# A change to a kernel

A Trainium2 kernel in Tile for eight cores. Each change is traced through the code before it is run; then its result is given, and at the end why.

## The inputs

From the reference program:

~~~python
D_MODEL = 1024
BATCH = 1
SEQ = 256
DEPTH = 1
N_HEADS = 16
HEAD_DIM = D_MODEL // N_HEADS
D_FF = ((8 * D_MODEL // 3 + 255) // 256) * 256
CONV_WIDTH = 3
N_MIXERS = 2
MOBA_BLOCK = 256
MOBA_TOPK = 3
MOBA_QCHUNK = 32
SB_QBLOCK = 128
REL_BUCKETS = 32
REL_MAX_DIST = 128
NORM_EPS = 1e-6
NEG = -1e30
kernel_name = "moba_stickbreaking_convffn_hybrid"
_drawn_inputs = setup_float32
def setup_float32(seed: int = 0) -> dict:
    key = jax.random.key(0)
    ks = jax.random.split(key, 12)
    D, F = D_MODEL, D_FF
    f32 = jnp.float32
    return {
        "x": jax.random.normal(ks[0], (BATCH, SEQ, D), f32),
        "attn_norm": 1.0 + 0.02 * jax.random.normal(ks[1], (DEPTH, D), f32),
        "w_qkv": jax.random.normal(ks[2], (DEPTH, D, 3 * D), f32) * D ** -0.5,
        "w_o": jax.random.normal(ks[3], (DEPTH, D, D), f32) * D ** -0.5,
        "rel_bias": 0.5 * jax.random.normal(ks[4], (N_HEADS, REL_BUCKETS), f32),
        "ffn_norm": 1.0 + 0.02 * jax.random.normal(ks[5], (DEPTH, D), f32),
        "w_up": jax.random.normal(ks[6], (DEPTH, D, 2 * F), f32) * D ** -0.5,
        "conv_w": jax.random.normal(ks[7], (DEPTH, CONV_WIDTH, 2 * F), f32) * CONV_WIDTH ** -0.5,
        "conv_b": 0.02 * jax.random.normal(ks[8], (DEPTH, 2 * F), f32),
        "w_down": jax.random.normal(ks[9], (DEPTH, F, D), f32) * F ** -0.5,
        "final_norm": 1.0 + 0.02 * jax.random.normal(ks[10], (D,), f32),
    }
def setup_float32(seed=0):
    import zlib
    import numpy as np
    out = dict(_drawn_inputs(seed))
    spreads = {}
    factors = {'attn_norm': 7.05, 'ffn_norm': 3.673, 'conv_b': 3.938, 'final_norm': 2.917}
    for name, (base, spread) in spreads.items():
        noise = np.random.default_rng([zlib.crc32(name.encode()), seed]).standard_normal(out[name].shape)
        drawn = base * np.exp(spread * noise) if base else spread * noise
        out[name] = __import__('jax').numpy.asarray(drawn.astype(out[name].dtype))
    for name, factor in factors.items():
        out[name] = (out[name] * factor).astype(out[name].dtype)
    return out
def setup_inputs():
    return {k: jnp.asarray(v).astype(jnp.bfloat16) for k, v in setup_float32(0).items()}
~~~

## The kernel

This version passes the check below.

~~~python
import math
import ml_dtypes
import numpy as np
import concourse.bass as bass
from concourse import mybir
BF = mybir.dt.bfloat16
F32 = mybir.dt.float32
ACT = mybir.ActivationFunctionType
ALU = mybir.AluOpType
AX = mybir.AxisListType
RG = [list(range(8))]
EPS = 1e-6
NEG = -1e30
F = 2816
FC = 352
MT = [(0, 128), (128, 128), (256, 96)]
def input_shard_spec():
    eight = ("core_a", "core_b", "hbm")
    return {
        "w_o": (None, None, eight),
        "rel_bias": (eight, None),
        "w_down": (None, eight, None),
    }
def _bucket(n):
    n = max(n, 0)
    if n < 16:
        return n
    v = 16 + int(np.float32(np.log(np.float32(n) / np.float32(16)) / np.float32(math.log(8.0))) * np.float32(16))
    return min(v, 31)
F16 = mybir.dt.float16
WOFF = 67
def _consts():
    ident = np.eye(128, dtype=np.float32)
    win = np.zeros((128, 128 + WOFF), np.float32)
    for p in range(128):
        win[p, WOFF + 4 * (p % 16)] = 1.0
    g = np.zeros((128, 128), np.float32)
    for a in range(128):
        g[a, 4 * (a // 4) : 4 * (a // 4) + 4] = 1.0
    c = np.concatenate([ident[::-1], g, win], axis=1)
    er = np.zeros((128, 15 * 128), np.float32)
    er[:, 7 * 128 : 8 * 128] = ident
    oh = np.zeros((33, 384), np.float32)
    for j in range(383):
        dist = 255 - j
        oh[_bucket(dist) if dist >= 0 else 32, j] = 1.0
    bf = ml_dtypes.bfloat16
    return ident.astype(bf), c.astype(bf), er.astype(bf), oh.astype(bf)
def kernel(tc, ins, outs):
    nc = tc.nc
    out = outs[0]
    id_np, c_np, er_np, oh_np = _consts()
    id_d = nc.inline_tensor(id_np, name="id_const")
    c_d = nc.inline_tensor(c_np, name="c_const")
    er_d = nc.inline_tensor(er_np, name="er_const")
    oh_d = nc.inline_tensor(oh_np, name="oh_const")
    scratch = nc.dram_tensor("bias_scratch", [2, 384], BF)
    ET = mybir.EngineType
    with (
        tc.sbuf_pool(name="sb", bufs=1) as sb,
        tc.psum_pool(name="ps", bufs=4) as psp,
        tc.manual_schedule(engines={ET.PE, ET.Activation, ET.SP}),
    ):
        def pr(shape, dt=F32):
            return psp.tile(shape, dt, name="bank_r", tag="r")
        def po(shape, dt=F32):
            return psp.tile(shape, dt, name="bank_o", tag="o")
        relT = sb.tile([33, 2], BF, name="relT")
        nc.vector.memset(relT[32:33, :], NEG)
        nc.scalar.dma_start(out=relT[0:32, :], in_=ins["rel_bias"].rearrange("h b -> b h"))
        xt = sb.tile([128, 2, 1024], BF, name="xt")
        xv = ins["x"][0].rearrange("(t p) d -> t p d", p=128)
        nc.sync.dma_start(out=xt[:, 0, :], in_=xv[0])
        oh = sb.tile([33, 384], BF, name="oh")
        nc.scalar.dma_start(out=oh[:], in_=oh_d[:, :])
        idt = sb.tile([128, 128], BF, name="idt")
        nc.scalar.dma_start(out=idt[:], in_=id_d[:, :])
        ident = idt[:]
        nrm = sb.tile([16, 128], BF, name="nrm")
        nc.scalar.dma_start(out=nrm[0:8, :], in_=ins["attn_norm"][0].rearrange("(k p) -> k p", p=128))
        nc.scalar.dma_start(out=nrm[8:16, :], in_=ins["ffn_norm"][0].rearrange("(k p) -> k p", p=128))
        nc.sync.dma_start(out=xt[:, 1, :], in_=xv[1])
        pid = nc.sync.partition_id()
        wq = sb.tile([128, 3, 8, 128], BF, name="wq")
        wqv = ins["w_qkv"][0].rearrange("(k p) (j n) -> p k j n", p=128, j=3)
        for j in (1, 0, 2):
            nc.sync.dma_start(out=wq[:, j], in_=wqv[:, :, j, bass.ds(pid * 128, 128)])
        cst = sb.tile([128, 256 + 128 + WOFF], BF, name="cst")
        nc.sync.dma_start(out=cst[:], in_=c_d[:, :])
        flip = cst[:, 0:128]
        gmat = cst[:, 128:256]
        win = cst[:, 256:]
        xs = sb.tile([128, 2, 128], BF, name="xs")
        nc.sync.dma_start(
            out=xs[:], in_=ins["x"][0].rearrange("(t p) d -> p t d", p=128)[:, :, bass.ds(pid * 128, 128)]
        )
        wo = sb.tile([128, 8, 128], BF, name="wo")
        nc.sync.dma_start(out=wo[:], in_=ins["w_o"][0].rearrange("(p k) n -> p k n", k=8))
        wu = sb.tile([128, 8, 2, FC], BF, name="wu")
        wuv = ins["w_up"][0].rearrange("(k p) (s f) -> p k s f", p=128, s=2)
        for kk in range(2):
            for s in range(2):
                ks = slice(4 * kk, 4 * kk + 4)
                nc.sync.dma_start(out=wu[:, ks, s, :], in_=wuv[:, ks, s, bass.ds(pid * FC, FC)])
        cw = sb.tile([8, FC], BF, name="cw")
        nc.sync.dma_start(
            out=cw[0:6, :],
            in_=ins["conv_w"][0].rearrange("j (s f) -> j s f", s=2)[:, :, bass.ds(pid * FC, FC)],
        )
        nc.sync.dma_start(
            out=cw[6:8, :], in_=ins["conv_b"][0].rearrange("(s f) -> s f", s=2)[:, bass.ds(pid * FC, FC)]
        )
        er = sb.tile([128, 1024], BF, name="er")
        nc.sync.dma_start(out=er[:], in_=er_d[:, bass.ds((7 - pid) * 128, 1024)])
        wd = sb.tile([128, 3, 1024], BF, name="wd")
        for m, (m0, ml) in enumerate(MT):
            nc.sync.dma_start(out=wd[:ml, m, :], in_=ins["w_down"][0][m0 : m0 + ml, :])
        gf = sb.tile([128, 256], BF, name="gf")
        fn = ins["final_norm"][:]
        nc.sync.dma_start(out=gf[:], in_=bass.AP(fn.tensor, 0, [[0, 32], [256, 4], [1, 256]]))
        zr = sb.tile([128, 512], BF, name="zr")
        nc.vector.memset(zr[:], 0.0)
        ones = sb.tile([128, 128], BF, name="ones")
        nc.vector.memset(ones[:], 1.0)
        def warm(n, cols=512):
            p = po([128, 512])
            for _ in range(n):
                nc.tensor.matmul(p[:, :cols], ones[:], zr[:, :cols], start=True, stop=True)
        nc.scalar.preload_act_table_set("natural_log_exp_and_others")
        onesf = sb.tile([128, 128], F32, name="onesf")
        nc.vector.memset(onesf[:], 1.0)
        epst = sb.tile([128, 1], F32, name="epst")
        nc.vector.memset(epst[:], EPS)
        vz = sb.tile([128, 2, 256], BF, name="vz")
        nc.gpsimd.memset(vz[:], 0.0)
        kz = sb.tile([128, 2, 256], F16, name="kz")
        nc.gpsimd.memset(kz[:], 0.0)
        warm(5)
        pb = pr([2, 384])
        nc.tensor.matmul(pb[:], relT[:], oh[:], start=True, stop=True)
        bv = sb.tile([2, 384], BF, name="bv")
        nc.vector.tensor_copy(bv[:], pb[:])
        nc.scalar.dma_start(out=scratch[:, :], in_=bv[:])
        band = sb.tile([128, 2, 256], BF, name="band")
        skew = bass.AP(scratch[:, :].tensor, 0, [[1, 128], [384, 2], [1, 256]])
        nc.scalar.dma_start(out=band[:], in_=skew)
        pn = pr([128, 16], BF)
        nc.tensor.transpose(pn[:], nrm[:], ident[0:16, 0:16])
        gT = sb.tile([128, 16], F32, name="gT")
        nc.vector.tensor_copy(gT[:], pn[:])
        gB = sb.tile([128, 8, 128], BF, name="gB")
        nc.gpsimd.tensor_copy(gB[:], gT[:, 0:8].unsqueeze(2).to_broadcast([128, 8, 128]))
        ssq = sb.tile([128, 2], F32, name="ssq")
        sq = sb.tile([128, 2, 1024], BF, name="sq")
        xT = sb.tile([128, 8, 256], BF, name="xT")
        for t in range(2):
            nc.scalar.activation(sq[:, t, :], xt[:, t, :], ACT.Square, accum_out=ssq[:, t : t + 1])
            px = pr([128, 8, 128], BF)
            for k in range(8):
                nc.tensor.transpose(px[:, k, :], xt[:, t, k * 128 : (k + 1) * 128], ident)
            nc.vector.tensor_copy(xT[:, 0:4, t * 128 : (t + 1) * 128], px[:, 0:4])
            nc.vector.tensor_copy(xT[:, 4:8, t * 128 : (t + 1) * 128], px[:, 4:8])
        lnm = sb.tile([128, 2], F32, name="lnm")
        rs1 = sb.tile([128, 2], F32, name="rs1")
        nc.scalar.activation(lnm[:], ssq[:], ACT.Ln, bias=epst[:], scale=1.0 / 1024)
        nc.scalar.activation(rs1[:], lnm[:], ACT.Exp, scale=-0.5)
        dgf = sb.tile([128, 2, 128], F32, name="dgf")
        for t in range(2):
            nc.vector.tensor_scalar(dgf[:, t, :], ident, rs1[:, t : t + 1], None, ALU.mult)
        wg = sb.tile([128, 3, 8, 128], F16, name="wg")
        for j in (1, 0, 2):
            nc.vector.tensor_tensor(wg[:, j], wq[:, j], gB[:], ALU.mult)
        pk = po([128, 256])
        for k in range(8):
            nc.tensor.matmul(pk[:], wg[:, 1, k], xT[:, k, :], start=k == 0, stop=k == 7)
        prb = pr([128, 256])
        for t in range(2):
            nc.tensor.matmul(prb[:, t * 128 : (t + 1) * 128], onesf[:], dgf[:, t, :], start=True, stop=True)
        rsB = sb.tile([128, 256], F32, name="rsB")
        nc.vector.tensor_copy(rsB[:], prb[:])
        for h in range(2):
            hs = slice(64 * h, 64 * h + 64)
            nc.vector.tensor_tensor(kz[hs, h, :], pk[hs, :], rsB[hs, :], ALU.mult)
        pq = po([128, 256])
        for k in range(8):
            nc.tensor.matmul(pq[:], wg[:, 0, k], xT[:, k, :], start=k == 0, stop=k == 7)
        qT = sb.tile([128, 256], F16, name="qT")
        nc.vector.scalar_tensor_tensor(qT[:], pq[:], 0.125, rsB[:], ALU.mult, ALU.mult)
        s0 = pr([128, 2, 128])
        s1 = pr([128, 2, 256])
        nc.tensor.matmul(s0[:], flip, band[:, :, 128:256], start=True, stop=False)
        nc.tensor.matmul(s1[:], flip, band[:], start=True, stop=False)
        nc.tensor.matmul(s0[:], qT[:, 0:128], kz[:, :, 0:128], start=False, stop=True)
        nc.tensor.matmul(s1[:], qT[:, 128:256], kz[:], start=False, stop=True)
        pv = po([128, 2, 128])
        for t in range(2):
            for k in range(8):
                nc.tensor.matmul(
                    pv[:, t, :], xT[:, k, t * 128 : (t + 1) * 128], wg[:, 2, k], start=k == 0, stop=k == 7
                )
        P0 = sb.tile([128, 2, 128], BF, name="P0")
        P1 = sb.tile([128, 2, 256], BF, name="P1")
        nmx = sb.tile([128, 2, 2], F32, name="nmx")
        sm = sb.tile([128, 2, 2], F32, name="sm")
        rc = sb.tile([128, 2, 2], F32, name="rc")
        sS, sP = (s0, s1), (P0, P1)
        for t in range(2):
            nc.vector.tensor_reduce(nmx[:, t, :], sS[t][:], AX.X, ALU.max, negate=True)
            for h in range(2):
                nc.scalar.activation(
                    sP[t][:, h, :], sS[t][:, h, :], ACT.Exp, bias=nmx[:, t, h : h + 1], accum_out=sm[:, t, h : h + 1]
                )
            nc.vector.reciprocal(rc[:, t, :], sm[:, t, :])
            for h in range(2):
                nc.vector.tensor_scalar(sP[t][:, h, :], sP[t][:, h, :], rc[:, t, h : h + 1], None, ALU.mult)
        for t in range(2):
            vd = vz[:, t, :]
            vdst = bass.AP(vd.tensor, vd.offset, [vd.ap[0], [192, 2], [1, 64]])
            nc.scalar.activation(vdst, pv[:, t].rearrange("p (h c) -> p h c", h=2), ACT.Copy, scale=rs1[:, t : t + 1])
        PT0 = sb.tile([128, 2, 128], BF, name="PT0")
        PT1 = sb.tile([128, 2, 2, 128], BF, name="PT1")
        oT = sb.tile([128, 256], BF, name="oT")
        p0 = pr([128, 2, 128], BF)
        for h in range(2):
            nc.tensor.transpose(p0[:, h, :], P0[:, h, :], ident)
        nc.vector.tensor_copy(PT0[:], p0[:])
        p1 = pr([128, 2, 2, 128], BF)
        for h in range(2):
            for kt in range(2):
                nc.tensor.transpose(p1[:, h, kt, :], P1[:, h, kt * 128 : (kt + 1) * 128], ident)
        o0 = po([128, 128])
        for h in range(2):
            nc.tensor.matmul(o0[:], vz[:, 0, h * 128 : h * 128 + 128], PT0[:, h, :], start=h == 0, stop=h == 1)
        nc.vector.tensor_copy(PT1[:], p1[:])
        nc.scalar.copy(oT[:, 0:128], o0[:])
        o1 = po([128, 128])
        for n, (kt, h) in enumerate([(0, 0), (0, 1), (1, 0), (1, 1)]):
            nc.tensor.matmul(o1[:], vz[:, kt, h * 128 : h * 128 + 128], PT1[:, h, kt, :], start=n == 0, stop=n == 3)
        nc.vector.tensor_copy(oT[:, 128:256], o1[:])
        og = sb.tile([128, 8, 256], BF, name="og")
        with tc.collective(replica_groups=RG, shared_outs=[og[:]], sems=1) as cc:
            inc = cc.remote_dma_broadcast_einops(
                og[:], oT[:], remote_sem=cc.sems[0], repeat="R (a k) f -> S (R a) k f", sizes={"k": 8}
            )
            cc.wait_inc(cc.sems[0], inc, acquire=[og[:]])
        cwT = sb.tile([128, 3, 8], F32, name="cwT")
        pc = pr([128, 3, 8], BF)
        for m, (m0, ml) in enumerate(MT):
            nc.tensor.transpose(pc[:ml, m, :], cw[:, m0 : m0 + ml], ident[0:8, 0:8])
        for m, (m0, ml) in enumerate(MT):
            nc.vector.tensor_copy(cwT[:ml, m, :], pc[:ml, m, :])
        for k in range(8):
            w2 = wu[:, k].rearrange("p s f -> p (s f)")
            nc.vector.tensor_scalar(w2, w2, gT[:, 8 + k : 9 + k], None, ALU.mult)
        dg = sb.tile([128, 3, 6, 128], BF, name="dg")
        for m, (m0, ml) in enumerate(MT):
            for j in range(6):
                nc.gpsimd.tensor_scalar(dg[:ml, m, j, :ml], ident[:ml, :ml], cwT[:ml, m, j : j + 1], None, ALU.mult)
        ph = pr([128, 256])
        for t in range(2):
            nc.tensor.matmul(
                ph[:, t * 128 : (t + 1) * 128], xs[:, t, :], ident, start=t == 0, stop=False, skip_group_check=True
            )
        warm(6)
        for k in range(8):
            nc.tensor.matmul(ph[:], wo[:, k, :], og[:, k, :], start=False, stop=k == 7, skip_group_check=True)
        hT = sb.tile([128, 256], BF, name="hT")
        nc.vector.tensor_copy(hT[:], ph[:])
        hg = sb.tile([128, 8, 256], BF, name="hg")
        with tc.collective(replica_groups=RG, shared_outs=[hg[:]], sems=1) as cc:
            inc = cc.remote_dma_broadcast_einops(hg[:], hT[:], remote_sem=cc.sems[0], repeat="R p f -> S p R f")
            cc.wait_inc(cc.sems[0], inc, acquire=[hg[:]])
        def perm_in(ap):
            return ap.rearrange("f (s t p) -> f t s p", s=8, t=2)
        def perm_out(ap):
            return ap.rearrange("f (t s p) -> f t s p", s=8, t=2)
        hP = sb.tile([128, 256], BF, name="hP")
        for t in range(2):
            nc.vector.tensor_copy(perm_out(hP[:])[:, t], perm_in(hT[:])[:, t])
        warm(2)
        pd = {}
        for t in range(2):
            for hf in range(2):
                p = pd[t, hf] = po([128, 512])
                nc.tensor.matmul(
                    p[:], hP[:, t * 128 : t * 128 + 128], er[:, hf * 512 : hf * 512 + 512], start=True, stop=False
                )
        hsq = sb.tile([128, 8, 256], BF, name="hsq")
        nc.vector.tensor_tensor(hsq[:, 0:4], hg[:, 0:4], hg[:, 0:4], ALU.mult)
        nc.vector.tensor_tensor(hsq[:, 4:8], hg[:, 4:8], hg[:, 4:8], ALU.mult)
        pu = {}
        def up(m, s):
            m0, ml = MT[m]
            p = pu[m, s] = pr([128, 256])
            for k in range(8):
                nc.tensor.matmul(p[:ml, :], wu[:, k, s, m0 : m0 + ml], hg[:, k, :], start=k == 0, stop=k == 7)
        uS = sb.tile([128, 6, 258], BF, name="uS")
        nc.gpsimd.memset(uS[:, :, 0:2], 0.0)
        aT = sb.tile([128, 3, 256], BF, name="aT")
        sg = sb.tile([128, 3, 256], BF, name="sg")
        rs2 = sb.tile([128, 256], F32, name="rs2")
        ln2 = sb.tile([128, 256], F32, name="ln2")
        def evac(m, s):
            m0, ml = MT[m]
            nc.vector.tensor_tensor(uS[:ml, 2 * m + s, 2:258], pu[m, s][:ml, :], rs2[:ml, :], ALU.mult)
        pcs = {}
        def conv(m, s):
            m0, ml = MT[m]
            u = uS[:ml, 2 * m + s, :]
            p = pcs[m, s] = pr([128, 256])
            for j in range(3):
                nc.tensor.matmul(p[:ml, :], dg[:ml, m, 2 * j + s, :ml], u[:, j : j + 256], start=j == 0, stop=j == 2)
        def act(m):
            m0, ml = MT[m]
            nc.scalar.activation(sg[:ml, m, :], pcs[m, 0][:ml, :], ACT.Silu, bias=cwT[:ml, m, 6:7])
            for t in range(2):
                nc.vector.scalar_tensor_tensor(
                    perm_out(aT[:ml, m, :])[:, t],
                    perm_in(pcs[m, 1][:ml, :])[:, t],
                    cwT[:ml, m, 7:8],
                    perm_in(sg[:ml, m, :])[:, t],
                    ALU.add,
                    ALU.mult,
                )
        up(0, 0)
        p2 = pr([128, 256])
        for k in range(8):
            nc.tensor.matmul(p2[:], ones[:], hsq[:, k, :], start=k == 0, stop=k == 7)
        nc.scalar.activation(ln2[:], p2[:], ACT.Ln, bias=epst[:], scale=1.0 / 1024)
        nc.scalar.activation(rs2[:], ln2[:], ACT.Exp, scale=-0.5)
        nc.scalar.preload_act_table(ACT.Silu)
        up(0, 1)
        evac(0, 0)
        evac(0, 1)
        up(1, 0)
        evac(1, 0)
        conv(0, 0)
        conv(0, 1)
        act(0)
        up(1, 1)
        evac(1, 1)
        up(2, 0)
        evac(2, 0)
        conv(1, 0)
        conv(1, 1)
        act(1)
        up(2, 1)
        evac(2, 1)
        def down(m, t, hf):
            m0, ml = MT[m]
            nc.tensor.matmul(
                pd[t, hf][:],
                aT[:ml, m, t * 128 : t * 128 + 128],
                wd[:ml, m, hf * 512 : hf * 512 + 512],
                start=False,
                stop=m == 2,
            )
        for t in range(2):
            for hf in range(2):
                down(0, t, hf)
        conv(2, 0)
        conv(2, 1)
        act(2)
        nc.scalar.preload_act_table_set("natural_log_exp_and_others")
        for t in range(2):
            for hf in range(2):
                down(1, t, hf)
        pz = pr([128, 256])
        dS = [sb.tile([128, 1024], BF, name=f"dS{t}") for t in range(2)]
        rv = [sb.tile([128, 1024], BF, name=f"rv{t}") for t in range(2)]
        for t in range(2):
            for hf in range(2):
                cs = slice(hf * 512, hf * 512 + 512)
                down(2, t, hf)
                if hf == 0:
                    nc.vector.tensor_copy(dS[t][:, cs], pd[t, hf][:])
                else:
                    nc.scalar.copy(dS[t][:, cs], pd[t, hf][:])
        with tc.collective(replica_groups=RG, shared_outs=[rv[0][:], rv[1][:]], sems=2) as cc:
            incs = [
                cc.remote_dma_broadcast_einops(
                    rv[t][:], dS[t][:], remote_sem=cc.sems[t], rearrange="R (S p) c -> S (R p) c"
                )
                for t in range(2)
            ]
            for t in range(2):
                cc.wait_inc(cc.sems[t], incs[t], acquire=[rv[t][:]])
        gmf = sb.tile([128, 128], F32, name="gmf")
        nc.gpsimd.tensor_copy(gmf[:], gmat)
        warm(5)
        for t in range(2):
            for q in range(4):
                o = WOFF - (64 * t + q)
                nc.tensor.matmul(
                    pz[:], win[:, o : o + 128], rv[t][:, q * 256 : (q + 1) * 256],
                    start=t + q == 0, stop=t + q == 4,
                )
        zs = sb.tile([128, 256], BF, name="zs")
        sz = sb.tile([128, 1], F32, name="sz")
        nc.scalar.activation(zs[:], pz[:], ACT.Square, accum_out=sz[:])
        pg = pr([128, 1])
        nc.tensor.matmul(pg[:], gmf[:], sz[:], start=True, stop=True)
        ln3 = sb.tile([128, 1], F32, name="ln3")
        rs3 = sb.tile([128, 1], F32, name="rs3")
        nc.scalar.activation(ln3[:], pg[:], ACT.Ln, bias=epst[:], scale=1.0 / 1024)
        nc.scalar.activation(rs3[:], ln3[:], ACT.Exp, scale=-0.5)
        fo = sb.tile([128, 256], BF, name="fo")
        nc.vector.scalar_tensor_tensor(fo[:], pz[:], rs3[:], gf[:], ALU.mult, ALU.mult)
        fg = sb.tile([128, 8, 256], BF, name="fg")
        with tc.collective(replica_groups=RG, shared_outs=[fg[:]], sems=1) as cc:
            inc = cc.remote_dma_broadcast_einops(fg[:], fo[:], remote_sem=cc.sems[0], repeat="R p f -> S p R f")
            cc.wait_inc(cc.sems[0], inc, acquire=[fg[:]])
        nc.sync.dma_start(out=out[0].rearrange("(r x) (q n) -> (x q) r n", r=8, q=4), in_=fg[:])
~~~

## The check

Each version is built for the chip and then run in the instruction-level simulator with its race detector on. The run must end, and the outputs must be finite and agree with the reference within bounds. A version can fail by a data race, a semaphore race, a deadlock, NaN or inf, wrong values, a read of memory that it has not written, or a refusal by the build. The simulator fills memory that was never written with NaN and refuses most reads of bytes that still belong to an earlier tile. Tile gives a tile its slot at its first write; tiles of one tag take their slots in the order in which the code first writes them, while other ready work may be reordered; a deadlock over slots is found when the kernel is built.

## Change 1, to the kernel above

~~~diff
--- before.py
+++ after.py
@@ -38,48 +38,43 @@
     for a in range(128):
         g[a, 4 * (a // 4) : 4 * (a // 4) + 4] = 1.0
     c = np.concatenate([ident[::-1], g, win], axis=1)
-    er = np.zeros((128, 15 * 128), np.float32)
-    er[:, 7 * 128 : 8 * 128] = ident
     oh = np.zeros((33, 384), np.float32)
     for j in range(383):
         dist = 255 - j
         oh[_bucket(dist) if dist >= 0 else 32, j] = 1.0
     bf = ml_dtypes.bfloat16
-    return ident.astype(bf), c.astype(bf), er.astype(bf), oh.astype(bf)
+    return ident.astype(bf), c.astype(bf), oh.astype(bf)
 def kernel(tc, ins, outs):
     nc = tc.nc
     out = outs[0]
-    id_np, c_np, er_np, oh_np = _consts()
+    id_np, c_np, oh_np = _consts()
     id_d = nc.inline_tensor(id_np, name="id_const")
     c_d = nc.inline_tensor(c_np, name="c_const")
-    er_d = nc.inline_tensor(er_np, name="er_const")
     oh_d = nc.inline_tensor(oh_np, name="oh_const")
-    scratch = nc.dram_tensor("bias_scratch", [2, 384], BF)
     ET = mybir.EngineType
     with (
         tc.sbuf_pool(name="sb", bufs=1) as sb,
         tc.psum_pool(name="ps", bufs=4) as psp,
-        tc.manual_schedule(engines={ET.PE, ET.Activation, ET.SP}),
+        tc.manual_schedule(engines={ET.PE, ET.Activation, ET.SP, ET.DVE}),
     ):
         def pr(shape, dt=F32):
             return psp.tile(shape, dt, name="bank_r", tag="r")
         def po(shape, dt=F32):
             return psp.tile(shape, dt, name="bank_o", tag="o")
-        relT = sb.tile([33, 2], BF, name="relT")
-        nc.vector.memset(relT[32:33, :], NEG)
-        nc.scalar.dma_start(out=relT[0:32, :], in_=ins["rel_bias"].rearrange("h b -> b h"))
         xt = sb.tile([128, 2, 1024], BF, name="xt")
         xv = ins["x"][0].rearrange("(t p) d -> t p d", p=128)
-        nc.sync.dma_start(out=xt[:, 0, :], in_=xv[0])
-        oh = sb.tile([33, 384], BF, name="oh")
-        nc.scalar.dma_start(out=oh[:], in_=oh_d[:, :])
+        nc.scalar.dma_start(out=xt[:, 0, :], in_=xv[0])
         idt = sb.tile([128, 128], BF, name="idt")
         nc.scalar.dma_start(out=idt[:], in_=id_d[:, :])
         ident = idt[:]
-        nrm = sb.tile([16, 128], BF, name="nrm")
-        nc.scalar.dma_start(out=nrm[0:8, :], in_=ins["attn_norm"][0].rearrange("(k p) -> k p", p=128))
-        nc.scalar.dma_start(out=nrm[8:16, :], in_=ins["ffn_norm"][0].rearrange("(k p) -> k p", p=128))
-        nc.sync.dma_start(out=xt[:, 1, :], in_=xv[1])
+        nrm = sb.tile([8, 128], BF, name="nrm")
+        nc.scalar.dma_start(out=nrm[:], in_=ins["attn_norm"][0].rearrange("(k p) -> k p", p=128))
+        nc.scalar.dma_start(out=xt[:, 1, :], in_=xv[1])
+        relT = sb.tile([33, 2], BF, name="relT")
+        nc.vector.memset(relT[32:33, :], NEG)
+        nc.gpsimd.dma_start(out=relT[0:32, :], in_=ins["rel_bias"].rearrange("h b -> b h"))
+        oh = sb.tile([33, 384], BF, name="oh")
+        nc.gpsimd.dma_start(out=oh[:], in_=oh_d[:, :])
         pid = nc.sync.partition_id()
         wq = sb.tile([128, 3, 8, 128], BF, name="wq")
         wqv = ins["w_qkv"][0].rearrange("(k p) (j n) -> p k j n", p=128, j=3)
@@ -90,18 +85,6 @@
         flip = cst[:, 0:128]
         gmat = cst[:, 128:256]
         win = cst[:, 256:]
-        xs = sb.tile([128, 2, 128], BF, name="xs")
-        nc.sync.dma_start(
-            out=xs[:], in_=ins["x"][0].rearrange("(t p) d -> p t d", p=128)[:, :, bass.ds(pid * 128, 128)]
-        )
-        wo = sb.tile([128, 8, 128], BF, name="wo")
-        nc.sync.dma_start(out=wo[:], in_=ins["w_o"][0].rearrange("(p k) n -> p k n", k=8))
-        wu = sb.tile([128, 8, 2, FC], BF, name="wu")
-        wuv = ins["w_up"][0].rearrange("(k p) (s f) -> p k s f", p=128, s=2)
-        for kk in range(2):
-            for s in range(2):
-                ks = slice(4 * kk, 4 * kk + 4)
-                nc.sync.dma_start(out=wu[:, ks, s, :], in_=wuv[:, ks, s, bass.ds(pid * FC, FC)])
         cw = sb.tile([8, FC], BF, name="cw")
         nc.sync.dma_start(
             out=cw[0:6, :],
@@ -110,20 +93,30 @@
         nc.sync.dma_start(
             out=cw[6:8, :], in_=ins["conv_b"][0].rearrange("(s f) -> s f", s=2)[:, bass.ds(pid * FC, FC)]
         )
+        xs = sb.tile([128, 2, 128], BF, name="xs")
+        nc.sync.dma_start(
+            out=xs[:], in_=ins["x"][0].rearrange("(t p) d -> p t d", p=128)[:, :, bass.ds(pid * 128, 128)]
+        )
+        g2b = sb.tile([128, 1], BF, name="g2b")
+        nc.sync.dma_start(out=g2b[:], in_=ins["ffn_norm"][0, bass.ds(pid * 128, 128)].rearrange("(p o) -> p o", o=1))
+        wo = sb.tile([128, 8, 128], BF, name="wo")
+        nc.sync.dma_start(out=wo[:], in_=ins["w_o"][0].rearrange("(p k) n -> p k n", k=8))
         er = sb.tile([128, 1024], BF, name="er")
-        nc.sync.dma_start(out=er[:], in_=er_d[:, bass.ds((7 - pid) * 128, 1024)])
-        wd = sb.tile([128, 3, 1024], BF, name="wd")
-        for m, (m0, ml) in enumerate(MT):
-            nc.sync.dma_start(out=wd[:ml, m, :], in_=ins["w_down"][0][m0 : m0 + ml, :])
-        gf = sb.tile([128, 256], BF, name="gf")
-        fn = ins["final_norm"][:]
-        nc.sync.dma_start(out=gf[:], in_=bass.AP(fn.tensor, 0, [[0, 32], [256, 4], [1, 256]]))
+        nc.gpsimd.memset(er[:], 0.0)
+        nc.sync.dma_start(out=er[:, bass.ds(pid * 128, 128)], in_=id_d[:, :])
+        wu = [sb.tile([128, 4, 2, FC], BF, name=f"wu{kk}") for kk in range(2)]
+        wuv = ins["w_up"][0].rearrange("(k p) (s f) -> p k s f", p=128, s=2)
+        def load_wu(kk, s):
+            ks = slice(4 * kk, 4 * kk + 4)
+            nc.sync.dma_start(out=wu[kk][:, :, s, :], in_=wuv[:, ks, s, bass.ds(pid * FC, FC)])
+        for s in range(2):
+            load_wu(0, s)
         zr = sb.tile([128, 512], BF, name="zr")
         nc.vector.memset(zr[:], 0.0)
         ones = sb.tile([128, 128], BF, name="ones")
         nc.vector.memset(ones[:], 1.0)
-        def warm(n, cols=512):
-            p = po([128, 512])
+        def warm(n, cols=512, pool=po):
+            p = pool([128, 512])
             for _ in range(n):
                 nc.tensor.matmul(p[:, :cols], ones[:], zr[:, :cols], start=True, stop=True)
         nc.scalar.preload_act_table_set("natural_log_exp_and_others")
@@ -135,31 +128,41 @@
         nc.gpsimd.memset(vz[:], 0.0)
         kz = sb.tile([128, 2, 256], F16, name="kz")
         nc.gpsimd.memset(kz[:], 0.0)
-        warm(5)
+        sg8 = sb.tile([128, 256], F32, name="sg8")
+        nc.gpsimd.memset(sg8[:], 0.0)
+        uS = sb.tile([128, 6, 258], BF, name="uS")
+        nc.gpsimd.memset(uS[:, :, 0:2], 0.0)
+        warm(6)
+        pn = pr([128, 8], BF)
+        nc.tensor.transpose(pn[:], nrm[:], ident[0:8, 0:8])
+        gT = sb.tile([128, 8], F32, name="gT")
+        nc.vector.tensor_copy(gT[:], pn[:])
+        ssq = sb.tile([128, 2], F32, name="ssq")
+        sq = sb.tile([128, 2, 1024], BF, name="sq")
+        xT = sb.tile([128, 8, 256], F16, name="xT")
+        def xpose(t):
+            nc.scalar.activation(sq[:, t, :], xt[:, t, :], ACT.Square, accum_out=ssq[:, t : t + 1])
+            px = pr([128, 8, 128], BF)
+            for k in range(8):
+                nc.tensor.transpose(px[:, k, :], xt[:, t, k * 128 : (k + 1) * 128], ident)
+            for k0 in (0, 4):
+                nc.vector.tensor_tensor(
+                    xT[:, k0 : k0 + 4, t * 128 : (t + 1) * 128],
+                    px[:, k0 : k0 + 4],
+                    gT[:, k0 : k0 + 4].unsqueeze(2).to_broadcast([128, 4, 128]),
+                    ALU.mult,
+                )
+        xpose(0)
         pb = pr([2, 384])
         nc.tensor.matmul(pb[:], relT[:], oh[:], start=True, stop=True)
         bv = sb.tile([2, 384], BF, name="bv")
         nc.vector.tensor_copy(bv[:], pb[:])
-        nc.scalar.dma_start(out=scratch[:, :], in_=bv[:])
         band = sb.tile([128, 2, 256], BF, name="band")
-        skew = bass.AP(scratch[:, :].tensor, 0, [[1, 128], [384, 2], [1, 256]])
-        nc.scalar.dma_start(out=band[:], in_=skew)
-        pn = pr([128, 16], BF)
-        nc.tensor.transpose(pn[:], nrm[:], ident[0:16, 0:16])
-        gT = sb.tile([128, 16], F32, name="gT")
-        nc.vector.tensor_copy(gT[:], pn[:])
-        gB = sb.tile([128, 8, 128], BF, name="gB")
-        nc.gpsimd.tensor_copy(gB[:], gT[:, 0:8].unsqueeze(2).to_broadcast([128, 8, 128]))
-        ssq = sb.tile([128, 2], F32, name="ssq")
-        sq = sb.tile([128, 2, 1024], BF, name="sq")
-        xT = sb.tile([128, 8, 256], BF, name="xT")
-        for t in range(2):
-            nc.scalar.activation(sq[:, t, :], xt[:, t, :], ACT.Square, accum_out=ssq[:, t : t + 1])
-            px = pr([128, 8, 128], BF)
-            for k in range(8):
-                nc.tensor.transpose(px[:, k, :], xt[:, t, k * 128 : (k + 1) * 128], ident)
-            nc.vector.tensor_copy(xT[:, 0:4, t * 128 : (t + 1) * 128], px[:, 0:4])
-            nc.vector.tensor_copy(xT[:, 4:8, t * 128 : (t + 1) * 128], px[:, 4:8])
+        for h in range(2):
+            row = bv[h : h + 1, :]
+            skew = bass.AP(row.tensor, row.offset, [row.ap[0], [1, 128], [1, 256]])
+            nc.gpsimd.dma_start(out=band[:, h, :], in_=skew)
+        xpose(1)
         lnm = sb.tile([128, 2], F32, name="lnm")
         rs1 = sb.tile([128, 2], F32, name="rs1")
         nc.scalar.activation(lnm[:], ssq[:], ACT.Ln, bias=epst[:], scale=1.0 / 1024)
@@ -167,12 +170,9 @@
         dgf = sb.tile([128, 2, 128], F32, name="dgf")
         for t in range(2):
             nc.vector.tensor_scalar(dgf[:, t, :], ident, rs1[:, t : t + 1], None, ALU.mult)
-        wg = sb.tile([128, 3, 8, 128], F16, name="wg")
-        for j in (1, 0, 2):
-            nc.vector.tensor_tensor(wg[:, j], wq[:, j], gB[:], ALU.mult)
         pk = po([128, 256])
         for k in range(8):
-            nc.tensor.matmul(pk[:], wg[:, 1, k], xT[:, k, :], start=k == 0, stop=k == 7)
+            nc.tensor.matmul(pk[:], wq[:, 1, k], xT[:, k, :], start=k == 0, stop=k == 7)
         prb = pr([128, 256])
         for t in range(2):
             nc.tensor.matmul(prb[:, t * 128 : (t + 1) * 128], onesf[:], dgf[:, t, :], start=True, stop=True)
@@ -183,7 +183,7 @@
             nc.vector.tensor_tensor(kz[hs, h, :], pk[hs, :], rsB[hs, :], ALU.mult)
         pq = po([128, 256])
         for k in range(8):
-            nc.tensor.matmul(pq[:], wg[:, 0, k], xT[:, k, :], start=k == 0, stop=k == 7)
+            nc.tensor.matmul(pq[:], wq[:, 0, k], xT[:, k, :], start=k == 0, stop=k == 7)
         qT = sb.tile([128, 256], F16, name="qT")
         nc.vector.scalar_tensor_tensor(qT[:], pq[:], 0.125, rsB[:], ALU.mult, ALU.mult)
         s0 = pr([128, 2, 128])
@@ -196,7 +196,7 @@
         for t in range(2):
             for k in range(8):
                 nc.tensor.matmul(
-                    pv[:, t, :], xT[:, k, t * 128 : (t + 1) * 128], wg[:, 2, k], start=k == 0, stop=k == 7
+                    pv[:, t, :], xT[:, k, t * 128 : (t + 1) * 128], wq[:, 2, k], start=k == 0, stop=k == 7
                 )
         P0 = sb.tile([128, 2, 128], BF, name="P0")
         P1 = sb.tile([128, 2, 256], BF, name="P1")
@@ -243,40 +243,65 @@
                 og[:], oT[:], remote_sem=cc.sems[0], repeat="R (a k) f -> S (R a) k f", sizes={"k": 8}
             )
             cc.wait_inc(cc.sems[0], inc, acquire=[og[:]])
+        for s in range(2):
+            nc.vector.tensor_copy(wu[1][:, 0, s, 0:1], oT[:, 255:256])
+        for s in range(2):
+            load_wu(1, s)
         cwT = sb.tile([128, 3, 8], F32, name="cwT")
         pc = pr([128, 3, 8], BF)
         for m, (m0, ml) in enumerate(MT):
             nc.tensor.transpose(pc[:ml, m, :], cw[:, m0 : m0 + ml], ident[0:8, 0:8])
-        for m, (m0, ml) in enumerate(MT):
-            nc.vector.tensor_copy(cwT[:ml, m, :], pc[:ml, m, :])
-        for k in range(8):
-            w2 = wu[:, k].rearrange("p s f -> p (s f)")
-            nc.vector.tensor_scalar(w2, w2, gT[:, 8 + k : 9 + k], None, ALU.mult)
+        nc.vector.tensor_copy(cwT[:, 0:2, :], pc[:, 0:2, :])
+        nc.vector.tensor_copy(cwT[:96, 2, :], pc[:96, 2, :])
+        g2 = sb.tile([128, 1], F32, name="g2")
+        nc.vector.tensor_copy(g2[:], g2b[:])
         dg = sb.tile([128, 3, 6, 128], BF, name="dg")
-        for m, (m0, ml) in enumerate(MT):
+        def mk_dg(m):
+            m0, ml = MT[m]
             for j in range(6):
-                nc.gpsimd.tensor_scalar(dg[:ml, m, j, :ml], ident[:ml, :ml], cwT[:ml, m, j : j + 1], None, ALU.mult)
+                nc.vector.tensor_scalar(dg[:ml, m, j, :ml], ident[:ml, :ml], cwT[:ml, m, j : j + 1], None, ALU.mult)
+        mk_dg(0)
+        mk_dg(1)
         ph = pr([128, 256])
         for t in range(2):
             nc.tensor.matmul(
                 ph[:, t * 128 : (t + 1) * 128], xs[:, t, :], ident, start=t == 0, stop=False, skip_group_check=True
             )
-        warm(6)
+        warm(9)
         for k in range(8):
             nc.tensor.matmul(ph[:], wo[:, k, :], og[:, k, :], start=False, stop=k == 7, skip_group_check=True)
         hT = sb.tile([128, 256], BF, name="hT")
-        nc.vector.tensor_copy(hT[:], ph[:])
+        nc.vector.tensor_scalar(hT[:], ph[:], g2[:], None, ALU.mult)
+        hq = sb.tile([128, 256], BF, name="hq")
+        nc.scalar.activation(hq[:], ph[:], ACT.Square)
+        pss = pr([128, 256])
+        nc.tensor.matmul(pss[:], ones[:], hq[:], start=True, stop=True)
+        srow = sb.tile([1, 256], F32, name="srow")
+        nc.vector.tensor_copy(srow[:], pss[0:1, :])
         hg = sb.tile([128, 8, 256], BF, name="hg")
-        with tc.collective(replica_groups=RG, shared_outs=[hg[:]], sems=1) as cc:
+        with tc.collective(replica_groups=RG, shared_outs=[hg[:], sg8[0:8, :]], sems=2) as cc:
             inc = cc.remote_dma_broadcast_einops(hg[:], hT[:], remote_sem=cc.sems[0], repeat="R p f -> S p R f")
+            inc2 = cc.remote_dma_broadcast_einops(
+                sg8[0:8, :], srow[:], remote_sem=cc.sems[1], repeat="R p f -> S (R p) f"
+            )
             cc.wait_inc(cc.sems[0], inc, acquire=[hg[:]])
+            cc.wait_inc(cc.sems[1], inc2, acquire=[sg8[0:8, :]])
+        wd = sb.tile([128, 3, 1024], BF, name="wd")
+        for m, (m0, ml) in enumerate(MT):
+            nc.vector.tensor_copy(wd[:ml, m, 0:1], hT[:ml, 255:256])
+        for m, (m0, ml) in enumerate(MT):
+            nc.sync.dma_start(out=wd[:ml, m, :], in_=ins["w_down"][0][m0 : m0 + ml, :])
+        gf = sb.tile([128, 256], BF, name="gf")
+        fn = ins["final_norm"][:]
+        nc.sync.dma_start(out=gf[:], in_=bass.AP(fn.tensor, 0, [[0, 32], [256, 4], [1, 256]]))
         def perm_in(ap):
             return ap.rearrange("f (s t p) -> f t s p", s=8, t=2)
         def perm_out(ap):
             return ap.rearrange("f (t s p) -> f t s p", s=8, t=2)
         hP = sb.tile([128, 256], BF, name="hP")
         for t in range(2):
-            nc.vector.tensor_copy(perm_out(hP[:])[:, t], perm_in(hT[:])[:, t])
+            nc.vector.tensor_copy(perm_out(hP[:])[:, t], perm_in(ph[:])[:, t])
+        mk_dg(2)
         warm(2)
         pd = {}
         for t in range(2):
@@ -285,17 +310,13 @@
                 nc.tensor.matmul(
                     p[:], hP[:, t * 128 : t * 128 + 128], er[:, hf * 512 : hf * 512 + 512], start=True, stop=False
                 )
-        hsq = sb.tile([128, 8, 256], BF, name="hsq")
-        nc.vector.tensor_tensor(hsq[:, 0:4], hg[:, 0:4], hg[:, 0:4], ALU.mult)
-        nc.vector.tensor_tensor(hsq[:, 4:8], hg[:, 4:8], hg[:, 4:8], ALU.mult)
+        warm(6, pool=pr)
         pu = {}
         def up(m, s):
             m0, ml = MT[m]
             p = pu[m, s] = pr([128, 256])
             for k in range(8):
-                nc.tensor.matmul(p[:ml, :], wu[:, k, s, m0 : m0 + ml], hg[:, k, :], start=k == 0, stop=k == 7)
-        uS = sb.tile([128, 6, 258], BF, name="uS")
-        nc.gpsimd.memset(uS[:, :, 0:2], 0.0)
+                nc.tensor.matmul(p[:ml, :], wu[k // 4][:, k % 4, s, m0 : m0 + ml], hg[:, k, :], start=k == 0, stop=k == 7)
         aT = sb.tile([128, 3, 256], BF, name="aT")
         sg = sb.tile([128, 3, 256], BF, name="sg")
         rs2 = sb.tile([128, 256], F32, name="rs2")
@@ -324,8 +345,7 @@
                 )
         up(0, 0)
         p2 = pr([128, 256])
-        for k in range(8):
-            nc.tensor.matmul(p2[:], ones[:], hsq[:, k, :], start=k == 0, stop=k == 7)
+        nc.tensor.matmul(p2[:], onesf[:], sg8[:], start=True, stop=True)
         nc.scalar.activation(ln2[:], p2[:], ACT.Ln, bias=epst[:], scale=1.0 / 1024)
         nc.scalar.activation(rs2[:], ln2[:], ACT.Exp, scale=-0.5)
         nc.scalar.preload_act_table(ACT.Silu)
~~~

### Trace

1. Hunks in order.
- `_consts`/header: `er_np`, `er_d` and the DRAM `scratch` go; DVE joins `manual_schedule`.
- Loads: `xt` moves to the ACT queue; `relT` and `oh` move to the Pool queue; `nrm` shrinks to [8,128].
- SP loads are reordered: `g2b` is new, `er` is memset plus an identity DMA, `wu` becomes two tiles, and `wd`/`gf` move later.
- `warm` gains `pool`; `sg8` is new; the `uS` memset moves earlier.
- `xpose(t)` multiplies by `gT` into an F16 `xT`; `wg` and `gB` go; `band` comes straight from `bv`.
- After collective 1: dummy writes and `load_wu(1,s)`; `cwT` in two copies; `dg` on DVE.
- `hT` is scaled by `g2`; `hq`, `pss`, `srow` are new; collective 2 has two outputs and `sems=2`; `hP` reads `ph`; `p2` reads `sg8`.

2. Band source. `bass.AP(row.tensor, row.offset, [row.ap[0], [1,128], [1,256]])`. For h=0 the start is partition 0, and for h=1 partition 1. Dim 0 holds one partition, and both later dims step one element inside the row. The last element is 127+255=382, inside 384. The Trainium skill's SBUF page says later dims run along the same partition, which is exactly the need here. So band[p,h,c]=bv[h,p+c], the old values. Source shape [1,128,256] against [128,256]: `gf` already pairs [128,256] with [32,4,256], so the shapes need not match. `bv` is written whole by `tensor_copy(bv[:], pb[:])`, and both sides are BF, so no cast arises.

3. Does `er` still hold the same matrix? Old: identity at column 896 of 1920, window starting at (7-pid)*128, so it appears at pid*128. New: zeros, with the identity at `bass.ds(pid * 128, 128)`. pid=0 gives 0..127, pid=3 gives 384..511, pid=7 gives 896..1023. The bounds fit. The Pool memset and the SP DMA write one tile, a tracked write after write. How a runtime offset is resolved by the tracker is not printed; it is an access on the named tile `er[...]`.

4. Norm 1. `pn` is [128,8] with gT[p,k]=attn_norm[k*128+p]. `px` is BF in PSUM, 8*128*2=2048 bytes, one bank. The multiply takes one PSUM input and one SBUF input, which is legal for VectorE. xT[p,k,:] carries the channel k*128+p, so moving the gain from the weight to xT leaves each product alike. Could F16 overflow? Values near 5*7 are far below its limit. The F16 by BF pairing already existed, with the sides exchanged (`wg` F16 with `xT` BF). All readers of `wg` now name `wq`: j=1, 0 and 2.

5. PSUM slots, tag "r", four deep, in first-write order: pn 1, px0 2, pb 3, px1 4, prb 5, s0 6, s1 7, p0 8, p1 9, pc 10, ph 11, pss 12, warm 13, up00 14, p2 15, up01 16, up10 17, conv00 18, conv01 19, up11 20, up20 21, conv10 22, conv11 23, up21 24, conv20 25, conv21 26, pz 27, pg 28. With in-order PE and DVE, it is enough if, for each tile n, the last use of n-4 is earlier in the code.
- prb against pn: the `gT` copy is earlier. s1 against pb: the `bv` copy is earlier.
- warm 13 against p1: `PT1` is earlier. p2 against ph: its last reader is now the `hP` copy, before `up(0, 0)`.
- up01 against pss: `srow` is earlier. conv00 against up00: `evac(0, 0)` is earlier. up21 against up11: `evac(1, 1)` is earlier. conv21 against conv10: `act(1)` is earlier.
Every release precedes its claim.

6. Tag "o": warm 1, pk 2, pq 3, pv 4, o0 5, o1 6, warm(9) 7, warm(2) 8, pd 9 to 12, final warm 13. The four `pd` banks stay live until their `dS` copies, so another "o" request between them and `dS` would block. The new `warm(6, pool=pr)` uses "r". The final warm comes after the `dS` copies. No block.

7. Does DVE in program order make a cycle? `bv` waits for the PE product, which waits for Pool loads that need nothing from DVE and for the memset of `relT`, issued earlier. The `reciprocal` of t waits for ACT Exp of t, which waits for the reduction before it. `evac(0, 0)` waits for `rs2`, whose ACT and PE work depends on `sg8` and `srow`, both earlier. `act(0)` follows evac(1,0) on DVE, and neither needs a later DVE instruction. The order closes.

8. Dummy writes. `wu[1][:, 0, s, 0:1]` from `oT`, then a DMA over `wu[1][:, :, s, :]`: write after write on one tile, so the load waits for the copy. The DMA rewrites all 4*352 elements of each s before `up` reads `wu[k // 4][:, k % 4, s, ...]`; k=0 gives tile 0 row 0, k=5 tile 1 row 1, k=7 tile 1 row 3. The same holds for `wd`: rows 128, 128, 96 are loaded, and `down` reads only `:ml`. Both dummies read already written tiles.

9. Convolution constants. `pc[:, 0:2, :]` is written on 128 rows for m=0 and 1; the third copy takes 96. `mk_dg(2)` comes before `conv(2, 0)`. Nothing is read unwritten.

10. Norm 2. hT = ph*g2 with g2[p]=ffn_norm[pid*128+p]; hg[p,R,:] then has the gain of channel R*128+p, the old gT[:,8+k]. The residual must stay unscaled: `hP` reads `perm_in(ph[:])`, not `hT`. The statistic must be unscaled too: `hq` squares `ph`. `pss` sums 128 channels; `srow` takes row 0; sg8 row R holds core R's sum. `p2` sums all 128 rows, of which 8..127 are zero by `memset(sg8[:], 0.0)`. The total over 1024 channels meets `scale=1.0 / 1024`. Values hold.

11. DVE and ACT both read `ph` in one bank, where the skill's PSUM page warns that reads against reads also collide. Tile orders same-bank pairs of two engines, so `hT`, `hq` and `hP` do not overlap across engines.

12. Collective 2. Could a peer's row land before the local memset of `sg8`? `shared_outs=[hg[:], sg8[0:8, :]]` declares the slice, as a write after the memset; the internals of the ready handshake are not printed. The two broadcasts use `sems[0]` and `sems[1]`, each with its own wait and acquire, so no increment serves both. With p=1, `S (R p) f` puts core R on partition R, eight rows, 256 floats each. `p2` reads after the acquire.

13. Weighing. No step ended in a fault. Removed blocks took no needed wait with them, since `scratch` had only the band as reader. The riskiest new access is the remote write into `sg8[0:8, :]` over memset bytes, closed by its listing in `shared_outs` and by `cc.wait_inc(cc.sems[1], inc2, acquire=[sg8[0:8, :]])`. Next is the runtime-offset write into `er`, resting on tile tracking. The forecast is that the version passes.

Verdict before the run: it passes the check (chance of passing: 80 in 100).

### Result

The version passed the check.

## Why change 1 passed

A near version deadlocked:

~~~text
concourse.bass_interp.DeadlockException: Deadlock detected!
Tile bank_o_396 (needed by I-397, InstMatmult from kernel.py::121) is waiting for a slot of tag 'o' of pool 'ps' (bufs=4); all of that tag's slots are held by bank_o_388, bank_o_390, bank_o_392, bank_o_394.
If the tiles on a line above must be live at the same time, raise bufs= for their tag or give some of them another tag.
Core 0, ins I-398, InstMatmult from kernel.py::121 deadlocked waiting for instruction I-397, InstMatmult from kernel.py::121 to start in instruction I-398
Core 0, ins I-399, InstMatmult from kernel.py::121 deadlocked waiting for instruction I-398, InstMatmult from kernel.py::121 to start in instruction I-399
[cut]
~~~

From that version to this one:

~~~diff
--- before.py
+++ after.py
@@ -116,6 +116,6 @@
         ones = sb.tile([128, 128], BF, name="ones")
         nc.vector.memset(ones[:], 1.0)
-        def warm(n, cols=512):
-            p = po([128, 512])
+        def warm(n, cols=512, pool=po):
+            p = pool([128, 512])
             for _ in range(n):
                 nc.tensor.matmul(p[:, :cols], ones[:], zr[:, :cols], start=True, stop=True)
@@ -311,5 +311,5 @@
                     p[:], hP[:, t * 128 : t * 128 + 128], er[:, hf * 512 : hf * 512 + 512], start=True, stop=False
                 )
-        warm(6)
+        warm(6, pool=pr)
         pu = {}
         def up(m, s):
~~~

The place nearest to failure is the new six-matmul warm-up, between the four `pd` tiles being started and `up(0, 0)`. In the printed order, tag "o" is first written by `warm(6)`, `pk`, `pq`, `pv`, `o0`, `o1`, `warm(9)`, `warm(2)`, then the four `pd` tiles. With `bufs=4`, those four fill the tag. Each `pd` is freed only after its last `down` product and its copy into `dS`, both later in the code, and PE is under `manual_schedule`, so it keeps that order. A further "o" tile requested there waits for a slot that only later PE work can release.

`warm(6, pool=pr)` prevents this by taking a slot of "r". That is its 13th tile and can take the slot of `p1`, freed by the copy into `PT1`.

The near version differs only there: `warm(6)` drew from `po`. Its message says `bank_o_396`, needed by I-397, waits while `bank_o_388`, `bank_o_390`, `bank_o_392` and `bank_o_394` hold every slot. Those are likely the four `pd` tiles; the message does not say so. The rule comes from the message and the code's order. In the kernel before the change, no "o" tile was requested between `pd` and `dS`.

The trace in hindsight. The forecast was right. Step 6 decided it: four `pd` banks live until their `dS` copies, the new warm-up on "r", the final one after the `dS` copies. The recount gives 28 tiles of tag "r" and 13 of "o", as the trace has them.

Step 9 is false in "the third copy takes 96": there are only two copies, and the second, `cwT[:96, 2, :]`, takes the 96 rows.

Steps 3 and 12 left open the tracking of the runtime offset into `er` and the ready handshake for `sg8`. The pass shows that the simulator and its detector report nothing there; it does not settle the chip.

Step 13 named the `sg8` write as riskiest; the near version's failure lay in the pool tag that step 6 had closed.

To carry over. When a scratch or warm-up PSUM tile is added while accumulators of its tag are still open, count the live tiles of that tag against `bufs` and check that one slot is free or is freed by work earlier in the fixed engine order.
